# A change to a kernel

A Trainium2 kernel in Tile. Each change is traced through the code before it is run; then its result is given, and at the end why.

## The inputs

From the reference program:

~~~python
D_MODEL = 1024
BATCH = 1
SEQ = 1024
DEPTH = 1
CTX_LEN = 256
GRID_W = 64
A_CHUNK = 2 * GRID_W
A_WIDTH = D_MODEL
A_GROUPS = 8
A_GROUP_DIM = A_WIDTH // A_GROUPS
GLA_HEADS = 4
GLA_DK = D_MODEL // 2
GLA_DV = D_MODEL
GLA_HEAD_K = GLA_DK // GLA_HEADS
GLA_HEAD_V = GLA_DV // GLA_HEADS
GLA_GATE_RANK = 16
GLA_TAU = 16.0
GLA_CHUNK = 64
N_EXPERTS = 16
N_EXPERT_GROUPS = 4
EXPERTS_PER_GROUP = N_EXPERTS // N_EXPERT_GROUPS
TOP_K = 2
D_EXPERT = 3 * D_MODEL // 2
MOE_BLOCK = 128
EPS = 1e-6
IN_SIZES = (2 * A_WIDTH, GLA_DK, GLA_DK, GLA_DV, GLA_DV, GLA_GATE_RANK, GLA_GATE_RANK, 2 * D_MODEL)
IN_COLS = sum(IN_SIZES)
kernel_name = "hybrid_gmlp_gla_moe_diffusion_block"
_drawn_inputs = setup_inputs
def setup_inputs(seed: int = 0) -> dict:
    key = jax.random.key(seed)
    ks = iter(jax.random.split(key, 32))
    nrm = lambda shape, std: jax.random.normal(next(ks), shape, jnp.float32) * std
    L = DEPTH
    return {
        "x": nrm((BATCH, SEQ, D_MODEL), 1.0),
        "c": nrm((BATCH, D_MODEL), 1.0),
        "ctx": nrm((BATCH, CTX_LEN, D_MODEL), 1.0),
        "c_ctx": nrm((D_MODEL,), 1.0),
        "w_mod": nrm((L, D_MODEL, 6 * D_MODEL), 0.5 * D_MODEL ** -0.5),
        "b_mod": nrm((L, 6 * D_MODEL), 0.01),
        "g_norm1": 1.0 + nrm((L, D_MODEL), 0.01),
        "g_norm2": 1.0 + nrm((L, D_MODEL), 0.01),
        "w_in": nrm((L, D_MODEL, IN_COLS), D_MODEL ** -0.5),
        "w_gate2": nrm((L, 2, GLA_GATE_RANK, GLA_DK), GLA_GATE_RANK ** -0.5),
        "b_gate2": nrm((L, 2, GLA_DK), 0.1),
        "gla_norm_g": 1.0 + nrm((L, GLA_DV), 0.01),
        "sgu_ln_g": 1.0 + nrm((L, A_WIDTH), 0.01),
        "sgu_ln_b": nrm((L, A_WIDTH), 0.01),
        "sgu_w": nrm((L, A_GROUPS, A_CHUNK, A_CHUNK), A_CHUNK ** -0.5),
        "sgu_b": 1.0 + nrm((L, A_GROUPS, A_CHUNK), 0.01),
        "w_branch_a": nrm((L, A_WIDTH, D_MODEL), A_WIDTH ** -0.5),
        "w_branch_b": nrm((L, GLA_DV, D_MODEL), GLA_DV ** -0.5),
        "b_branch": nrm((L, 2 * D_MODEL), 0.01),
        "w_out": nrm((L, D_MODEL, D_MODEL), D_MODEL ** -0.5),
        "w_router": nrm((D_MODEL, N_EXPERTS), D_MODEL ** -0.5),
        "b_router": nrm((N_EXPERTS,), 0.01),
        "w_exp_gate": nrm((L, N_EXPERTS, D_MODEL, D_EXPERT), D_MODEL ** -0.5),
        "w_exp_up": nrm((L, N_EXPERTS, D_MODEL, D_EXPERT), D_MODEL ** -0.5),
        "w_exp_down": nrm((L, N_EXPERTS, D_EXPERT, D_MODEL), D_EXPERT ** -0.5),
        "g_final": 1.0 + nrm((D_MODEL,), 0.01),
    }
def setup_inputs(seed=0):
    import zlib
    import numpy as np
    out = dict(_drawn_inputs(seed))
    spreads = {}
    factors = {'ctx': 3.81,
     'c_ctx': 5.384,
     'g_norm1': 5.775,
     'g_norm2': 18.203,
     'b_gate2': 4.632,
     'gla_norm_g': 99.708,
     'sgu_ln_g': 94.17,
     'sgu_ln_b': 92.332,
     'sgu_b': 64.0,
     'b_branch': 28.855,
     'b_router': 33.769,
     'g_final': 168.021}
    for name, (base, spread) in spreads.items():
        noise = np.random.default_rng([zlib.crc32(name.encode()), seed]).standard_normal(out[name].shape)
        drawn = base * np.exp(spread * noise) if base else spread * noise
        out[name] = __import__('jax').numpy.asarray(drawn.astype(out[name].dtype))
    for name, factor in factors.items():
        out[name] = (out[name] * factor).astype(out[name].dtype)
    return out
~~~

## The kernel

This version passes the check below. Parts that the changes do not touch are left out, as marked.

~~~python
import numpy as np
import concourse.bacc as bacc
import concourse.bass as bass
import concourse.tile as tile
from concourse import bass_utils, mybir
F32 = mybir.dt.float32
F32R = mybir.dt.float32r
BF16 = mybir.dt.bfloat16
I32 = mybir.dt.int32
U32 = mybir.dt.uint32
AF = mybir.ActivationFunctionType
ALU = mybir.AluOpType
# ... lines 13 to 16 left out
S = 1024
D = 1024
CT = 256
E = 16
# ... lines 21 to 31 left out
FIRST = "x1 i w0 x2 q0 w1 w2 q1 w3 w4 w5 w6 w7".split()
STEPS = """N1 C10 M0 C11 C12 P0 C13 N2 W36 L3 C20 C21 S0 Q0 M1 C22 C23 P1 G00 Q1 M2 G01 P2 Q2 M3 G02 P3 S1 Q3 M4 G03 P4 G10 G11 Q4 M5 G12 P5 G13 F Q5 M6
G04 G14 P6 L4 Q6 M7 G05 P7 G15 N3 Q7 D3 G06 G16 G07 G17 N4"""
ROWS = False
GA, SIDE = 1, (2, 2, 2, 2, 2, 2, 2, 2)
VORD = [2, 3, 4, 5, 0, 1, 6, 7, 8, 9]
AHEAD = 10
PC = [(0, 1, 2), (3,), (4,), (5, 6, 7)]
XAP = True
# ... lines 41 to 47 stand in the diff
C_C, C_CC, C_G1, C_BB, C_BM, C_GLA, C_LNG = 0, 8, 16, 24, 40, 56, 64
N_COLS = 72
W_CHUNKS = ([("v", 3072 + 264 * i, 264) for i in range(4)]
            + [("k", 2560 + 256 * i, 256) for i in range(2)]
            + [("q", 2048 + 256 * i, 256) for i in range(2)]
            + [("r", 4096 + 256 * i, 256) for i in range(4)]
            + [("gb", 6176 + 256 * i, 256) for i in range(4)]
# ... lines 55 to 64 left out
def constants():
# ... lines 66 to 74 left out
    i = np.concatenate([
        (s % 64) <= t64, (s % 64) >= t64,
        2 * (s + 128 * (np.arange(16) // 2)[None, :]) + (np.arange(16) % 2)[None, :],
        np.broadcast_to(2 * (S + np.arange(CAP) % TRASH)[:, None], (CAP, 16)).reshape(128, 144),
# ... lines 79 to 87 left out
    sl = np.zeros((128, 4, 16), np.float32)
    sl[:, 0] = RANK
    sl[:, 1] = 128 + 32 * np.array(UNITS)
    sl[:, 2] = 16.0 ** ((e - 1) % 5)
    sl[:, 3] = 15 - e + 65536 * (e == 0)
    c = np.arange(128)[None, :]
    z = np.concatenate([
        np.broadcast_to(16 * c, (128, 128)), 32 + 0 * s, 1 + 0 * s, -(S + s), S + s,
# ... lines 96 to 98 left out
    return f, i, g.reshape(128, 96), ((s - t) % 32 == 0).astype(np.float32), z, sl.reshape(128, 64)
# ... lines 100 to 103 left out
def lay_out(x, c, ctx, c_ctx, w_mod, b_mod, g_norm1, g_norm2, w_in, w_gate2, b_gate2, gla_norm_g, sgu_ln_g,
# ... lines 105 to 117 left out
    A["g2"] = np.repeat(f(np.asarray(g_norm2)[0].reshape(2, 4, 128)), 32, 1)
# ... lines 119 to 135 left out
    wgu = np.stack([w.reshape(E, 4, 2, 128, 3, 4, 128) for w in (wg, wu)], 6)
    A["w_gu"] = np.ascontiguousarray(wgu.transpose(0, 4, 1, 3, 2, 5, 6, 7).reshape(E, 12, 128, 2048))
    A["w_d"] = np.ascontiguousarray(wd.reshape(E, 6, 2, 128, D).transpose(0, 1, 3, 2, 4).reshape(E, 6, 128, 2048))
    A["kf"], A["ki"], A["kg"], A["k32"], A["kz"], A["ks"] = constants()
    return A
def body(tc, A, out):
    nc = tc.nc
    V, SC, PE, GP, SP = nc.vector, nc.scalar, nc.tensor, nc.gpsimd, nc.sync
    dr = tc.alloc_tile_pool(name="dr", bufs=1, space=DRAM)
    def scratch(shape, name, dt=F32):
        return dr.tile(list(shape), dt, name=name)
    kT_d = scratch((128, 4, S), "kT_d")
    qT_d = scratch((128, 4, S), "qT_d")
    v_d = scratch((S, 2, D), "v_d", F32R)
    vh_d = scratch((S, D), "vh_d")
    u_d = scratch((128, 8, S), "u_d")
    ma_d = scratch((128, 8, S), "ma_d")
    ga_d = scratch((128, 8, S), "ga_d")
    r_d = scratch((S, D), "r_d")
    gbl_d = scratch((128, 8, S), "gbl_d")
    o_d = scratch((S, D), "o_d")
# ... lines 157 to 159 left out
    x1_d = scratch((S + TRASH, D), "x1_d")
    h2_d = scratch((S + TRASH, 4 * QW), "h2_d")
    cp = tc.alloc_tile_pool(name="cp", bufs=1)
    ps = tc.alloc_tile_pool(name="ps", bufs=1, space=PSUM)
# ... lines 164 to 166 left out
    def ax(name="ax"):
        return ps.tile([128, 512], F32, name=name, tag="ax", bufs=AXB)
    kf = cp.tile([128, 384], F32, name="kf")
    ident, ones, rankm = (kf[:, 128 * i:128 * i + 128] for i in range(3))
    cols = cp.tile([128, N_COLS], F32, name="cols")
    SP.dma_start(cols, A["cols"])
    mods = cp.tile([128, 2, 16], F32, name="mods")
# ... lines 174 to 180 stand in the diff
    def rstd(dst, ssum, n, scale, pool):
        m = pool.tile([128, n], F32, name="rs_m", bufs=3)
        V.tensor_scalar(m, ssum, scale, EPS, op0=ALU.mult, op1=ALU.add)
        y = pool.tile([128, n], F32, name="rs_y", bufs=3)
        t = pool.tile([128, n], F32, name="rs_t", bufs=3)
        V.tensor_scalar(t.bitcast(I32), m.bitcast(I32), 1, None, op0=ALU.logical_shift_right)
        V.tensor_scalar(y.bitcast(I32), t.bitcast(I32), -1, 0x5F3759DF, op0=ALU.mult, op1=ALU.add)
        for i in range(3):
            V.tensor_mul(t, y, y)
            V.scalar_tensor_tensor(t, t, -0.5, m, op0=ALU.mult, op1=ALU.mult)
            V.scalar_tensor_tensor(dst if i == 2 else y, t, 1.5, y, op0=ALU.add, op1=ALU.mult)
    hp = tc.alloc_tile_pool(name="hp", bufs=1)
    WMAX = 8 * 264
    off = {}
    o0 = 0
    for ch in W_CHUNKS:
        off.setdefault(ch[0], []).append((o0, ch[2]))
        o0 += 8 * ch[2]
    def split(raw, n, k, hi_pool, tag="w"):
        wh = hi_pool.tile([128, WMAX], F32R, name="wh", tag="wh", bufs=2)
        wl = hi_pool.tile([128, WMAX], F32R, name="wl", tag="wl", bufs=2)
        SC.activation(wh[:, :n], raw[:, :n], AF.Copy)
        V.tensor_sub(wl[:, :n], raw[:, :n], wh[:, :n].bitcast(F32))
        w = n // k
        return (wh[:, :n].rearrange("p (k n) -> p k n", k=k), wl[:, :n].rearrange("p (k n) -> p k n", k=k))
# ... lines 206 to 212 left out
    def gemm(acc, Wst, Wmv, kk):
        n, tot = 0, 3 * kk
        for k in range(kk):
            for a, b in ((0, 0), (0, 1), (1, 0)):
                end = PE.matmul(acc, Wst[a](k), Wmv[b](k), start=n == 0, stop=n == tot - 1)
                n += 1
        return end
# ... lines 220 to 222 left out
    gp = tc.alloc_tile_pool(name="gp", bufs=1)
    lrT = gp.tile([98, CT + S], F32R, name="lrT")
    cx = tc.alloc_tile_pool(name="cx", bufs=1)
    ctx_kT = cx.tile([128, 4, CT], F32, name="ctx_kT")
    ctx_v = cx.tile([128, 2, 2, D], F32R, name="ctx_v")
    xp = tc.alloc_tile_pool(name="xp", bufs=1)
    wp = tc.alloc_tile_pool(name="wp", bufs=2, side="right", reuse_waits="tile")
    x0 = tc.alloc_tile_pool(name="x0", bufs=1, side="right")
    H = (lambda t0, tn: tuple(lambda k, a=a: a[:, k, t0 % 512:t0 % 512 + tn] for a in hx[t0 // 512]))
    HC = (lambda t0, tn: (lambda k: hch[:, k, t0:t0 + tn], lambda k: hcl[:, k, t0:t0 + tn]))
    W_ = (lambda w, c0, cn: (lambda k: w[0][:, k, c0:c0 + cn], lambda k: w[1][:, k, c0:c0 + cn]))
    def value_tile(j, w, i):
# ... lines 235 to 237 left out
        end = gemm(p[:, :264], src(t0, 128), W_(w, 0, 264), 8)
# ... lines 239 to 242 left out
        if i >= 2:
            GP.dma_start(v_d[t0:t0 + 128, :, cs], s)
        if j == 3:
            lr = tv.tile([128, 3, 32], F32, name="lr", bufs=4)
            V.tensor_copy(lr, p[:, None, 232:264].to_broadcast([128, 3, 32]))
            lrs.append((lr, i))
            if len(lrs) > 2:
                with tc.issue_after(end.ins):
                    low_rank(*lrs.pop(0))
    lrs = []
    def low_rank(lr, i):
        pt = ax()
        PE.transpose(pt[0:96, 0:128], lr.rearrange("p a b -> p (a b)"), ident)
        ts = slice(128 * i, 128 * i + 128)
        SC.activation(lrT[0:96, ts], pt[0:96, 0:128], AF.Copy)
        V.tensor_sub(lrT[32:64, ts], pt[32:64, 0:128], lrT[32:64, ts].bitcast(F32))
    silp = x0.tile([128, 8, 32], F32, name="silp")
    GP.memset(silp, 0.0)
    SC.activation(sil.rearrange("p k j -> p j k"), cols[:, 0:16].rearrange("p (j k) -> p j k", j=2), AF.Silu)
    GP.tensor_copy(silp[:, :, 0:2], sil)
# ... lines 263 to 269 left out
    def normed_rows(m):
        st = x0.tile([128, 2, 2], F32, name="st", bufs=2)
        for j in range(2):
            sq = x0.tile([128, D], BF16, name="sq", bufs=1)
            SC.activation(sq, xs_[m][j], AF.Square, accum_out=st[:, 0, j:j + 1])
        rstd(st[:, 1, :], st[:, 0, :], 2, 1.0 / D, x0)
        for j in range(2):
            if m in SCS:
                SC.activation(xs_[m][j], xs_[m][j], AF.Copy, scale=st[:, 1, j:j + 1])
            else:
                V.tensor_scalar(xs_[m][j], xs_[m][j], st[:, 1, j:j + 1], None, op0=ALU.mult)
    def turned(m, k0):
        xt = xs_[m]
        p = mm("xnt")
        for k in range(2):
            for j in range(2):
                c = 128 * (k0 + k)
                PE.transpose(p[:, 256 * k + 128 * j:256 * k + 128 * j + 128], xt[j][:, c:c + 128], ident)
        return p.rearrange("p (k t) -> p k t", k=2)
    def modulate(m):
        s = int(m == 0)
        hi, lo = (hch, hcl) if m == 0 else (a[:, :, 256 * (1 - m % 2):256 * (2 - m % 2)] for a in hx[(m - 1) // 2])
        for k0 in range(0, 8, 2):
            p = turned(m, k0)
            t = x0.tile([128, 2, 256], F32, name="t", bufs=2)
            for k in range(2):
                c = k0 + k
                if k in MODS:
                    SC.activation(t[:, k], p[:, k], AF.Identity, scale=mods[:, s, 8 + c:9 + c], bias=mods[:, s, c:c + 1])
                else:
                    V.tensor_scalar(t[:, k], p[:, k], mods[:, s, 8 + c:9 + c], mods[:, s, c:c + 1], op0=ALU.mult,
                                    op1=ALU.add)
            SC.activation(hi[:, k0:k0 + 2], t, AF.Copy)
            V.tensor_sub(lo[:, k0:k0 + 2], t, hi[:, k0:k0 + 2].bitcast(F32))
# ... lines 304 to 316 left out
    def mod_block(c):
# ... lines 318 to 321 left out
        for k in range(8):
            q = 32 * (k % 4)
            PE.matmul(p[q:q + 32, 0:256], silp[:, k, :], w[:, k, :], start=k < 4, stop=k >= 4, tile_position=(0, q))
# ... lines 325 to 327 left out
    def mod_cols(c):
        row, p = mrow[c], mm("modt")
        for u in range(2):
            PE.matmul(p[:, 2 * u:2 * u + 2], row[:, 128 * u:128 * u + 128], pick, start=True, stop=True)
# ... lines 332 to 335 left out
        V.tensor_scalar(mods[:, :, 8 + c], mods[:, :, 8 + c], 1.0, cols[:, C_G1 + c:C_G1 + c + 1], op0=ALU.add,
                        op1=ALU.mult)
# ... lines 338 to 353 left out
    GP.memset(junk, 0.0)
    def warm(n):
        p = ps.tile([128, 512], F32, name="warm", tag="gt", bufs=1)
        for _ in range(n):
            PE.matmul(p[:, 0:256], junk[:, 0:128], junk, start=True, stop=True)
# ... lines 359 to 364 left out
    def copied(m, k0):
        dst = raw[k0 // 4][:, k0 % 4:k0 % 4 + 2, 256 * m - 256:256 * m]
        if k0 % 4:
            SC.activation(dst, turned(m, k0), AF.Copy)
        else:
            V.tensor_copy(dst, turned(m, k0))
    def q_mod(c):
        r = raw[c // 4][:, c % 4]
        hi, lo = (a[:, c] for a in hx[0])
        V.tensor_scalar(r, r, mods[:, 0, 8 + c:9 + c], mods[:, 0, c:c + 1], op0=ALU.mult, op1=ALU.add)
        SC.activation(hi, r, AF.Copy)
        V.tensor_sub(lo, r, hi.bitcast(F32))
    def q_split(j):
        r = wraws[j]
        wh, wl = (wp.tile([128, WMAX], F32R, name=t, tag=t, bufs=2) for t in ("wh", "wl"))
        for h in range(2):
            hs = slice(1024 * h, 1024 * h + 1024)
            SC.activation(wh[:, hs], r[:, hs], AF.Copy)
            V.tensor_sub(wl[:, hs], r[:, hs], wh[:, hs].bitcast(F32))
        wq_[j] = tuple(a[:, 0:2048].rearrange("p (k n) -> p k n", k=8) for a in (wh, wl))
    def q_part(j, c):
        hi, lo = (a[:, c] for a in hx[0])
        for i in range(2):
            wh, wl = (w[:, c, 128 * i:128 * i + 128] for w in wq_[j])
            for n, (a, b) in enumerate(((wh, hi), (wl, hi), (wh, lo))):
                PE.matmul(accs[2 * j + i], a, b, start=c + n == 0, stop=(c, n) == (7, 2))
    def q_out(p, cc, t0):
        s = x0.tile([128, 512], F32, name="ks", bufs=2)
        SC.activation(s, p, AF.Copy, scale=128.0 ** -0.5)
# ... lines 394 to 436 left out
    tv = tc.alloc_tile_pool(name="tv", bufs=1, reuse_waits="tile")
    t1 = tc.alloc_tile_pool(name="t1", bufs=1, reuse_waits="tile")
    def mod_chunk(n):
        acc = t1.tile([128, 512], F32, name="macc", bufs=2)
# ... lines 441 to 522 left out
    sp = tc.alloc_tile_pool(name="sp", bufs=1, side="right", reuse_waits="tile")
# ... lines 524 to 549 left out
        SC.activation(l, l, AF.Exp, scale=-1.0)
        SC.activation(l, l, AF.Ln, bias=1.0)
        V.scalar_tensor_tensor(l, p, 0.0, l, op0=ALU.min, op1=ALU.subtract)
        r = l if d == 0 else l[:, ::-1]
        V.tensor_tensor_scan(r, starts, r, 0.0, op0=ALU.mult, op1=ALU.add)
        return la
    def gla_block(d, t0, kT, v, qT, pool, at=None, mk=None):
        f = d
        sec = 1 - f
        last = 63 if d == 0 else 0
# ... lines 560 to 581 left out
        if qT is not None:
# ... lines 583 to 587 left out
            pa = ax("att")
# ... lines 589 to 619 left out
    t1 = tc.alloc_tile_pool(name="t1", bufs=1, reuse_waits="tile")
# ... lines 621 to 623 left out
    side, ends = [], []
# ... lines 625 to 658 left out
    t1 = tc.alloc_tile_pool(name="t1", bufs=1, reuse_waits="tile")
    mk = sp.tile([128, 2, 64], I32, name="mk")
    SP.dma_start(mk.rearrange("p a b -> p (a b)"), A["ki"][:, 0:128])
    at = [sp.tile([128, 4, 128], F32, name=f"at{d}") for d in range(2)]
# ... lines 663 to 676 left out
    for i in range(8):
        for d in range(2):
# ... lines 679 to 701 left out
            ss = t1.tile([128, 8], F32, name="ss", bufs=2)
# ... lines 703 to 725 left out
    ps = tc.alloc_tile_pool(name="ps1", bufs=1, space=PSUM, reuse_waits="tile")
    MMB, AXB = 5, 3
    t1 = tc.alloc_tile_pool(name="t1", bufs=1, reuse_waits="tile")
# ... lines 729 to 747 left out
    zp = tc.alloc_tile_pool(name="zp", bufs=1, side="right", reuse_waits="tile")
    t2 = tc.alloc_tile_pool(name="t2", bufs=1, side="right", reuse_waits="tile")
# ... lines 750 to 797 left out
    t3 = tc.alloc_tile_pool(name="t3", bufs=1, reuse_waits="tile")
# ... lines 799 to 807 left out
    for j in range(4):
        w = wload(A["w_a"][j], 2048, 8)
        for cc in range(2):
            c = 2 * j + cc
            for t0 in (0, 512):
# ... lines 813 to 815 left out
                g0 = t3.tile([128, 512], F32, name="g0", bufs=2)
# ... lines 817 to 821 left out
    mt1, mt0 = (tc.alloc_tile_pool(name=f"mt{i}", bufs=1, side="right", reuse_waits="tile") for i in (1, 0))
    mT = [[mt.tile([128, 4, 8, 128], F32R, name=f"m{x}") for x in range(2)] for mt in (mt0, mt1)]
    GB = (lambda j: (lambda k: gbh[j][:, k, :], lambda k: gbl[j][:, k, :]))
    for j in range(4):
        w = wload(A["w_b"][j], 2048, 8)
        for cc in range(2):
            c = 2 * j + cc
            for th in range(2):
# ... lines 830 to 832 left out
                g0 = t3.tile([128, 512], F32, name="g0", bufs=2)
# ... lines 834 to 850 left out
    t1 = tc.alloc_tile_pool(name="t1", bufs=1, reuse_waits="tile")
    wo = []
    for j in range(4):
# ... lines 854 to 857 left out
        else:
            wh = t1.tile([128, 8, 256], F32R, name=f"woh{j}")
            wl = t1.tile([128, 8, 256], F32R, name=f"wol{j}")
# ... lines 861 to 886 left out
    def out_gemm(i, p, pieces):
        for n in pieces:
            q, k0 = n // 2, 4 * (n % 2)
# ... lines 890 to 894 left out
    def fetch(i):
        xt = t1.tile([128, D], F32, name="xt", bufs=2)
        SP.dma_start(xt, A["x"][128 * i:128 * i + 128])
        x1 = t1.tile([128, D], F32, name="x1", bufs=2)
        xa = t1.tile([128, D], F32, name="xa", bufs=1)
        h2 = t1.tile([128, 4, QW], F32, name="h2", bufs=2)
        ss = t1.tile([128, 4], F32, name="ss", bufs=2)
        R = t1.tile([128, 9, 16], F32, name="R", bufs=3)
        T = t1.tile([128, 24], F32, name="T", bufs=3)
        st_[i] = xt, x1, xa, h2, ss, R, T
    def residual(i, h, p):
        xt, x1, xa, h2, ss, _, _ = st_[i]
        hs = slice(512 * h, 512 * h + 512)
        V.tensor_mul(x1[:, hs], p, gt1[:, hs])
        end = V.tensor_add(x1[:, hs], x1[:, hs], xt[:, hs])
        SC.activation(h2[:, 2 * h:2 * h + 2, 0:256], x1[:, hs].rearrange("p (a b) -> p a b", a=2), AF.Square,
                      accum_out=ss[:, h:h + 1])
# ... lines 912 to 915 left out
    def turned_rows(i, h, hT):
        x1 = st_[i][1]
# ... lines 918 to 921 left out
    def second_rstd(i):
        ss = st_[i][4]
        V.tensor_add(ss[:, 2:3], ss[:, 0:1], ss[:, 1:2])
        rstd(ss[:, 3:4], ss[:, 2:3], 1, 1.0 / D, t1)
    def second_norm(i, last=False):
        xt, x1, xa, h2, ss, _, _ = st_[i]
        for h in range(2):
            if last:
                hs = slice(512 * h, 512 * h + 512)
                scaled = SC.activation(xa[:, hs], xa[:, hs], AF.Copy, scale=ss[:, 3:4])
                end = GP.tensor_add(h2[:, 2 * h:2 * h + 2, 0:256], xa[:, hs].rearrange("p (a b) -> p a b", a=2),
# ... lines 933 to 938 left out
    def logits(hT, last=False):
# ... lines 940 to 953 left out
    def choose(i, p):
        _, _, _, h2, ss, R, T = st_[i]
# ... lines 956 to 958 left out
        SC.activation(pr, L, AF.Exp, bias=T[:, 0:1])
# ... lines 960 to 969 left out
    def choose_in_group(i):
        _, _, _, h2, ss, R, T = st_[i]
# ... lines 972 to 987 left out
    def finish(i):
# ... lines 989 to 991 left out
        GP.memset(h2[:, :, 258:QW], 0.0)
        V.tensor_scalar(h2[:, :, 256:258], T[:, None, 8:10].to_broadcast([128, 4, 2]), T[:, 6:7], None, op0=ALU.mult)
        SC.dma_start(h2_d[128 * i:128 * i + 128], h2.rearrange("p h c -> p (h c)"))
    def place(i):
        _, _, _, _, _, R, T = st_[i]
        t16 = R[:, 5, :]
        p = ax("pos")
        PE.matmul(p[:, 0:16], ones, cum, start=True, stop=False)
        PE.matmul(p[:, 0:16], rankm, t16, start=False, stop=True)
        ts = R[:, 7, :]
        oh1, oh2, t16, u16 = (R[:, q, :] for q in range(3, 7))
        V.scalar_tensor_tensor(ts, p[:, 0:16], 16.0, kg[:, 0, :], op0=ALU.mult, op1=ALU.add)
        own_row(i)
        V.tensor_add(cum, cum, t16)
        for j, oh in ((0, oh1), (1, oh2)):
            V.scalar_tensor_tensor(u16, oh, 1.0, ts, op0=ALU.mult, op1=ALU.mult, accum_out=T[:, 20 + j:21 + j])
        tix[i] = cp.tile([128, 2], I32, name="tix", bufs=2)
        placed.append(V.tensor_copy(tix[i], T[:, 20:22]))
    def own_row(i):
        R = st_[i][5]
        V.tensor_scalar(own[:, i, :], kz[:, 0:128], R[:, 7, 0:1], R[:, 5, 0:1], op0=ALU.is_equal, op1=ALU.mult)
        V.tensor_copy(tri[:, i, 3:4], R[:, 4, 0:1])
    def own_rows():
        p = ax("own")
        for i in range(8):
            PE.matmul(p[:, 0:4], own[:, i, :], tri[:, i, :], start=i == 0, stop=i == 7)
        f = t1.tile([128, 4], F32, name="f3")
# ... lines 1019 to 1023 left out
        placed.append(V.tensor_copy(tk0, f[:, 0:1]))
        V.tensor_copy(ch0, f[:, 3:4])
    def scatter(i):
        for j in range(2):
            st = GP.indirect_dma_start(out=tab, out_offset=bass.IndirectOffsetOnAxis(ap=tix[i][:, j:j + 1], axis=0),
                                       in_=tok[:, 2 * i + j:2 * i + j + 1], in_offset=None)
            for o in scat:
                tc.declare_no_dep(st.ins, o.ins, reason="each entry of the table is written once")
            scat.append(st)
    order = [(e, n, i) for e in range(E) for n, k in (("w_gu", 12), ("w_d", 6)) for i in range(k)]
    pages = []
    used = [0, 0]
    def page_tile(shape):
        n = used[0] % 10
        used[0] += 1
        if n < 2:
            return wp.tile(shape, F32, name="praw", tag="wraw", bufs=2)
        if n < 6:
            return wq.tile(shape, F32, name="raw", bufs=4)
        return wp.tile(shape, F32, name="praw", tag=("wh", "wl")[n % 2], bufs=2)
# ... lines 1044 to 1047 left out
    def load():
        e, n, i = order.pop(0)
        raw = page_tile([128, 2048])
        pages.append([raw, None])
# ... lines 1052 to 1064 left out
    def page():
        raw_pages(1)
        hl = part(0)
        pages.pop(0)
        return tuple(hl[:, j, :].rearrange("p (k n) -> p k n", k=2) for j in range(2))
    for i in range(8):
# ... lines 1071 to 1073 left out
        if i == 4:
            mt0.release()
            wq = tc.alloc_tile_pool(name="wq", bufs=1, side="right", reuse_waits="tile")
# ... lines 1077 to 1094 left out
        end = residual(i, 1, p[1])
# ... lines 1096 to 1110 left out
    with tc.issue_after(end.ins):
# ... lines 1112 to 1118 left out
    with tc.issue_after(nt.ins):
# ... lines 1120 to 1123 left out
    PE.matmul(p[:, 0:16], ones, cum, start=True, stop=True)
    with tc.issue_after(placed[-1].ins):
# ... lines 1126 to 1128 left out
    ep_ = tc.alloc_tile_pool(name="ep", bufs=1, reuse_waits="tile")
    ps = tc.alloc_tile_pool(name="ps2", bufs=1, space=PSUM, reuse_waits="tile")
    def pt(name, tag, bufs):
        return ps.tile([128, 512], F32, name=name, tag=tag, bufs=bufs)
    h2_quarter = h2_d.rearrange("t (g c) -> (t g) c", g=4)
    def gather(dst, src, idx):
        return GP.indirect_dma_start(out=dst, out_offset=None, in_=src,
# ... lines 1136 to 1144 left out
    with tc.issue_after(counted.ins), tc.issue_after(scaled.ins):
# ... lines 1146 to 1150 left out
    with tc.issue_after(first_xa[1].ins):
# ... lines 1152 to 1161 left out
    tkA, chA, tkB, chB = tks[:, 0], chs[:, 0], tks[:, 1:3], chs[:, 1:3]
# ... lines 1163 to 1165 left out
    def places():
        X = mybir.AxisListType.X
        sq = [128, 16, 16]
        key = ep_.tile([128, 16], F32, name="key")
        V.scalar_tensor_tensor(key, cf, 16.0, ks[:, 3], op0=ALU.mult, op1=ALU.add)
        w = ep_.tile(sq, F32, name="w16")
        V.tensor_tensor(w, key[:, None, :].to_broadcast(sq), key[:, :, None].to_broadcast(sq), op=ALU.is_gt)
        rank = ep_.tile([128, 16], F32, name="rank")
        V.tensor_reduce(rank, w, axis=X, op=ALU.add)
        sel = ep_.tile(sq, F32, name="sel", tag="sel")
        V.tensor_tensor(sel, ks[:, 0, :, None].to_broadcast(sq), rank[:, None, :].to_broadcast(sq), op=ALU.is_equal)
        f = ep_.tile([128, 5, 16], F32, name="fi")
        V.tensor_copy(f[:, 0:3], ids)
        V.tensor_scalar(f[:, 3], ks[:, 3], -1.0, 15.0, op0=ALU.mult, op1=ALU.add)
# ... lines 1180 to 1182 left out
        for i in (3, 0, 1, 2, 4):
            V.tensor_tensor(w, sel, f[:, i, None, :].to_broadcast(sq), op=ALU.mult)
# ... lines 1185 to 1191 left out
        V.tensor_scalar(tks, ids, 1, None, op0=ALU.logical_shift_right)
        V.tensor_scalar(tkB, tkB, 4, quarter, op0=ALU.mult, op1=ALU.add)
        V.tensor_scalar(chs, ids, 1, None, op0=ALU.bitwise_and)
# ... lines 1195 to 1201 left out
    ep_.tile([128, 24], F32, name="pad_e")
    zf = ep_.tile([128, 512], F32, name="zf", tag="fq", bufs=FQB)
# ... lines 1204 to 1206 left out
    xbT = ep_.tile([128, 2, 2, 128], F32, name="xbT")
    aah = ep_.tile([128, 12, 128], F32R, name="aah")
    aal = ep_.tile([128, 12, 128], F32R, name="aal")
    abT = ep_.tile([128, 3, 2, 128], F32, name="abT")
    g2A = ep_.tile([128, 2, 512], F32, name="g2A")
    SP.dma_start(g2A, mod_d[6:8][None].to_broadcast([128, 2, 512]))
    g2B = ep_.tile([128, 256], F32, name="g2B")
# ... lines 1214 to 1226 stand in the diff
            PE.matmul(acc, zz[:, 0:128], zz, start=True, stop=False)
        for i, w in enumerate(pgs):
            for j in range(n):
                for k in range(2):
                    stop = last and (i, j, k) == (len(pgs) - 1, n - 1, 1)
                    for g in range(4):
                        end = PE.matmul(acc[32 * g:32 * g + 32, 256 * j:256 * j + 256], st(j, k0 + 2 * i + k),
                                        w[:, k, 256 * g:256 * g + 256], start=n == 1 and first and (i, k) == (0, 0),
                                        stop=stop, tile_position=(0, 32 * g))
        return end
# ... lines 1237 to 1241 left out
    def prep_a(e, xa, ga, ch):
        if e == 0:
            for _ in range(10 - AHEAD):
                tc.add_manual_dep(load().ins, ga.ins.name, SYNC, reason="the rows go first")
        for h in range(2):
            p = pt("xat", "pt", 2)
            for k in range(4):
                PE.transpose(p[:, 128 * k:128 * k + 128], xa[:, 2 * h + k // 2, 128 * (k % 2):128 * (k % 2) + 128],
# ... lines 1250 to 1252 left out
    def prep_b(e, xb, ch):
# ... lines 1254 to 1256 left out
        p = pt("xbt", "pt", 2)
        for k in range(2 * n):
            PE.transpose(p[:, 128 * k:128 * k + 128], xb[:, k // 2, 128 * (k % 2):128 * (k % 2) + 128], ident)
        SC.activation(xbT[:, 0:n].rearrange("p j h t -> p (j h t)"), p[:, 0:256 * n], AF.Copy)
        return [(xb[:, j, :], ch(j)) for j in range(n)]
    def gathered(e):
        return gather_rows(tkA[:, e:e + 1]), gather_b(e, lambda j: tkB[:, j, e:e + 1])[0]
    def prep(e, rows_a, rows_b):
        return prep_a(e, *rows_a, chA[:, e:e + 1]), prep_b(e, rows_b, lambda j: chB[:, j, e:e + 1])
    def split_a(p, hi, lo):
        pv = p.rearrange("p (k t) -> p k t", t=128)
        SC.activation(hi, pv, AF.Copy)
        V.tensor_sub(lo, pv, hi.bitcast(F32))
    def put(rows, idx, dst, others=(), after=()):
        st = GP.indirect_dma_start(out=dst, out_offset=bass.IndirectOffsetOnAxis(ap=idx, axis=0), in_=rows,
                                   in_offset=None, compute_op=ALU.add)
        for o in others:
            tc.declare_no_dep(st.ins, o.ins, reason="the blocks of an expert have no token in common")
        for o in after:
            tc.add_manual_dep(st.ins, o.ins.name, SYNC, reason="sums into the same rows")
        return st
    def overflow_block(e, b, row):
        q = tc.alloc_tile_pool(name="ov", bufs=1)
        qp = tc.alloc_tile_pool(name="ovp", bufs=1, space=PSUM)
# ... lines 1281 to 1284 left out
        V.tensor_scalar(tk, idx, 1, None, op0=ALU.logical_shift_right)
        x = q.tile([128, 4, QW], F32, name="x")
        GP.indirect_dma_start(out=x.rearrange("p h c -> p (h c)"), out_offset=None, in_=h2_d,
                              in_offset=bass.IndirectOffsetOnAxis(ap=tk, axis=0))
        ch = q.tile([128, 1], I32, name="ch")
        V.tensor_scalar(ch, idx, 1, None, op0=ALU.bitwise_and)
# ... lines 1291 to 1293 left out
        g2 = q.tile([128, 2, 512], F32, name="g2")
        SP.dma_start(g2, mod_d[6:8][None].to_broadcast([128, 2, 512]))
        def turned(src, n, name):
            dst = q.tile([128, n, 128], F32, name=name)
            for k in range(n):
                p = qp.tile([128, 128], F32, name="p", bufs=2)
                PE.transpose(p, src(k), ident)
                SC.activation(dst[:, k, :], p, AF.Copy)
            return dst
        def product(xT, w, kp):
            p = [qp.tile([128, 512], F32, name=f"acc{h}", bufs=2) for h in range(2)]
            for i in range(kp[1]):
# ... lines 1306 to 1308 left out
                for j in range(2):
                    for h in range(2):
                        PE.matmul(p[h], xT[:, 2 * i + j, :], raw[:, j, 512 * h:512 * h + 512],
# ... lines 1312 to 1315 left out
        for c in range(3):
            for h, p in enumerate(product(xT, A["w_gu"], (4 * c, 4))):
                s = a[:, 4 * c + 2 * h:4 * c + 2 * h + 2, :]
                pv = p.rearrange("p (g u n) -> p g u n", g=2, u=2)
                SC.activation(s, pv[:, :, 0], AF.Silu)
                V.tensor_mul(s, s, pv[:, :, 1])
        aT = turned(lambda k: a[:, k, :], 12, "aT")
        y = q.tile([128, D], F32, name="y")
        for h, p in enumerate(product(aT, A["w_d"], (0, 6))):
            V.scalar_tensor_tensor(y[:, 512 * h:512 * h + 512], p, wt, g2[:, h, :], op0=ALU.mult, op1=ALU.mult)
        put(y, tk, x1_d)
        qp.release()
        q.release()
    XA, AA = (xah, xal), (aah, aal)
    def xb_(j, k):
        return xbT[:, j, k % 2, 32 * (k // 2):32 * (k // 2) + 32]
    def ab_(j, k):
        return abT[:, k // 4, j, 32 * (k % 4):32 * (k % 4) + 32]
    fx = {}
    def rows_of(a, i):
        return a[256 * i:256 * i + 256].rearrange("(j p) c -> p j c", j=2)
    def fetched(i, pool=None):
# ... lines 1338 to 1352 stand in the diff
            SP.dma_start(tile_[32 * g:32 * g + 32],
                         bass.AP(tensor=a.tensor, offset=a.offset + r0 + 256 * g, ap=[[0, 32], [1, 256]]))
    def put_out(rows, idx, dst, top, others=()):
        st = GP.indirect_dma_start(out=dst, out_offset=bass.IndirectOffsetOnAxis(ap=idx, axis=0), in_=rows,
                                   in_offset=None, bounds_check=top, oob_is_err=False)
# ... lines 1358 to 1364 stand in the diff
                gf = ep_.tile([128, D], F32, name="gf")
                bcast("rows", 2 * D, D, gf)
                xg = ep_.tile([128, D], F32, name="xg", tag="xa", bufs=1)
                gather(xg, x1_d, tkA[:, E - 1:E])
                gq = ep_.tile([128, 256], F32, name="gq", tag="sel")
                quarters(2 * D, gq)
                k32 = ep_.tile([128, 128], F32, name="k32")
                SP.dma_start(k32, A["k32"])
                xq = ep_.tile([128, 2, 256], F32, name="xq", tag="xb", bufs=1)
                for j in range(UNITS[E - 1]):
                    gather(xq[:, j], x1_quarter, tkB[:, j, E - 1:E])
# ... lines 1376 to 1382 stand in the diff
    before = []
    def turned_a(c, sas, sb_, U, behind):
        with tc.issue_after(behind.ins):
            p = pt("aat", "pt", 2)
            for k in range(4):
                PE.transpose(p[:, 128 * k:128 * k + 128], sas[k // 2][:, k % 2, :], ident)
            split_a(p, aah[:, 4 * c:4 * c + 4, :], aal[:, 4 * c:4 * c + 4, :])
            if U:
                p = pt("abt", "pt", 2)
                for j in range(U):
                    PE.transpose(p[:, 128 * j:128 * j + 128], sb_[:, j, :], ident)
                SC.activation(abT[:, c, 0:U].rearrange("p j t -> p (j t)"), p[:, 0:128 * U], AF.Copy)
    for e in range(E):
        U = UNITS[e]
        left = None
        for c in range(3):
            pa, pb = [pt(f"pa{h}", "pa", 4) for h in range(2)], pt("pb", "pb", 2) if U else None
            if U:
                end = block_b(U, pb, xb_, 0, raw_pages(4), True, True)
                if left:
                    turned_a(*left, end)
            for k in range(4):
                end = block_a(pa, XA, 2 * k, page(), k == 0, k == 3)
                if k == 0 and left and not U:
                    turned_a(*left, end)
            if U:
                sb_ = ep_.tile([128, 2, 128], F32, name="sb_", bufs=2)
                pv = pb.rearrange("p (j u n) -> p j u n", j=2, u=2)[:, 0:U]
                SC.activation(sb_[:, 0:U], pv[:, :, 0], AF.Silu)
                V.tensor_mul(sb_[:, 0:U], sb_[:, 0:U], pv[:, :, 1])
            sas = []
# ... lines 1414 to 1420 stand in the diff
            if c == 0:
                (xw, cw), xbw = wAB
                with tc.issue_after(mul.ins):
                    wAB_ = weight(xw, cw, "wA"), [weight(*xbw[j], f"wB{j}") for j in range(U)]
# ... lines 1425 to 1467 stand in the diff
            if last:
                V.tensor_add(xg[:, hs], xg[:, hs], ya[:, hs])
                SC.activation(sq[:, hs], xg[:, hs], AF.Square, accum_out=sl[:, 4 + h:5 + h])
        if last:
            V.tensor_add(sl[:, 6:7], sl[:, 4:5], sl[:, 5:6])
            rstd(sl[:, 7:8], sl[:, 6:7], 1, 1.0 / D, ep_)
            V.scalar_tensor_tensor(xg, xg, sl[:, 7:8], gf, op0=ALU.mult, op1=ALU.mult)
            put_out(xg, tkA[:, e:e + 1], out, S - 1, ends)
        if last:
            break
        st = [put(ya, tkA[:, e:e + 1], x1_d, (), before)]
        for j in range(U):
            st.append(put(yb[:, j], tkB[:, j, e:e + 1], x1_quarter, st, before))
        before = st
# ... lines 1482 to 1486 left out
    with tc.If(any_more > 0):
        put(ya, tkA[:, E - 1:E], x1_d)
        for j in range(UNITS[E - 1]):
            put(yb[:, j], tkB[:, j, E - 1:E], x1_quarter)
        flat = more.rearrange("o b e -> o (b e)")
        with tc.For_i(0, E, 1) as e:
            with tc.For_i(0, 7, 1) as b:
                on = nc.values_load(flat[0:1, bass.ds(b * 16 + e, 1)], min_val=0, max_val=1)
                with tc.If(on > 0):
                    at_ = nc.values_load(flat[0:1, bass.ds(e + 112, 1)], min_val=0, max_val=15)
# ... lines 1497 to 1504 stand in the diff
    rp.release()
    cp.release()
    dr.release()
def kernel(**inputs):
    A = lay_out(**{k: np.asarray(v) for k, v in inputs.items()})
    nc = bacc.Bacc("TRN2", target_bir_lowering=False, num_devices=1)
    arrays, aps = {}, {}
# ... lines 1512 to 1514 left out
    out = nc.dram_tensor("out_0_dram", (S, D), F32, kind="ExternalOutput").ap()
# ... lines 1516 to 1518 left out
    return r.results[0]["out_0_dram"].reshape(1, S, D)
~~~

## The check

Each version is built for the chip and then run in the instruction-level simulator with its race detector on. The run must end, and the outputs must be finite and agree with the reference within bounds. A version can fail by a data race, a semaphore race, a deadlock, NaN or inf, wrong values, a read of memory that it has not written, or a refusal by the build. The simulator fills memory that was never written with NaN and refuses most reads of bytes that still belong to an earlier tile. Tile gives a tile its slot at its first write; tiles of one tag take their slots in the order in which the code first writes them, while other ready work may be reordered; a deadlock over slots is found when the kernel is built.

## Change 1, to the kernel above

~~~diff
--- before.py
+++ after.py
@@ -41,7 +41,7 @@
 FQB = 1
 EPX = 1
 FOLD = 2
-TAIL = dict(g0=["f0", "f1"], g1=["g", "f2", "f3"], g2=["n0", "n1"], d0=["n2"], d2=["n3"])
+TAIL = dict(g0=["f0", "f1"], g1=["g", "f2", "f3", "n0"], g2=["n2"])
 QW = 260
 RANK = (0, 2, 10, 3, 11, 4, 12, 5, 13, 6, 14, 7, 15, 8, 9, 1)
 UNITS = tuple(0 if r == 0 else 2 if r == 1 else 1 if r < 10 else 0 for r in RANK)
@@ -174,7 +174,7 @@
     sil = cp.tile([128, 8, 2], F32, name="sil")
     cp.tile([128, 16], F32, name="pad_l")
     rp = tc.alloc_tile_pool(name="rp", bufs=1, side="right")
-    rp.tile([128, 24], F32, name="pad_r")
+    rp.tile([128, 56], F32, name="pad_r")
     def bcast(key, r0, n, tile_, eng=None):
         a = A["rows"]
         (eng or SP).dma_start(tile_, bass.AP(tensor=a.tensor, offset=a.offset + r0, ap=[[0, 128], [1, n]]))
@@ -1214,13 +1214,13 @@
     for g in range(4):
         SP.dma_start(g2B[32 * g:32 * g + 32],
                      mod_d[6 + g // 2:7 + g // 2, 256 * (g % 2):256 * (g % 2) + 256].to_broadcast([32, 256]))
-    def block_a(acc, st, k0, pg, start, stop):
+    def block_a(acc, st, k0, pg, start, stop, in_turn=False):
         wh, wl = pg
-        for k in range(2):
-            for n, (x, w) in enumerate(((0, wh), (0, wl), (1, wh))):
-                for h in range(2):
-                    end = PE.matmul(acc[h], st[x][:, k0 + k, :], w[:, k, 512 * h:512 * h + 512],
-                                    start=start and (k, n) == (0, 0), stop=stop and (k, n) == (1, 2))
+        steps = [(h, k, n) for k in range(2) for n in range(3) for h in range(2)]
+        for h, k, n in sorted(steps) if in_turn else steps:
+            x, w = ((0, wh), (0, wl), (1, wh))[n]
+            end = PE.matmul(acc[h], st[x][:, k0 + k, :], w[:, k, 512 * h:512 * h + 512],
+                            start=start and (k, n) == (0, 0), stop=stop and (k, n) == (1, 2))
         return end
     def block_b(n, acc, st, k0, pgs, first, last):
         if n > 1 and first:
@@ -1338,15 +1338,16 @@
         fx[i] = (pool or ep_).tile([128, 2, D], F32, name="fx") if pool or i < EPX else page_tile([128, 2, D])
         GP.dma_start(fx[i], rows_of(x1_d, i))
     def normed(i, gf):
-        x1 = fx[i]
         sq = ep_.tile([128, D], BF16, name="fq", bufs=FQB)
-        ss = ep_.tile([128, 2, 2], F32, name="fs", bufs=2)
-        for j in range(2):
-            SC.activation(sq, x1[:, j], AF.Square, accum_out=ss[:, 0, j:j + 1])
-        rstd(ss[:, 1], ss[:, 0], 2, 1.0 / D, ep_)
-        for j in range(2):
-            V.scalar_tensor_tensor(x1[:, j], x1[:, j], ss[:, 1, j:j + 1], gf, op0=ALU.mult, op1=ALU.mult)
-        GP.dma_start(rows_of(out, i), x1)
+        ss = ep_.tile([128, 2, 4], F32, name="fs", bufs=2)
+        tiles = [fx[i + n // 2][:, n % 2] for n in range(4)]
+        for n, x1 in enumerate(tiles):
+            SC.activation(sq, x1, AF.Square, accum_out=ss[:, 0, n:n + 1])
+        rstd(ss[:, 1], ss[:, 0], 4, 1.0 / D, ep_)
+        for n, x1 in enumerate(tiles):
+            V.scalar_tensor_tensor(x1, x1, ss[:, 1, n:n + 1], gf, op0=ALU.mult, op1=ALU.mult)
+            if n % 2:
+                GP.dma_start(rows_of(out, i + n // 2), fx[i + n // 2])
     def quarters(r0, tile_):
         a = A["rows"]
         for g in range(4):
@@ -1358,7 +1359,7 @@
         for o in others:
             tc.declare_no_dep(st.ins, o.ins, reason="the blocks of an expert have no token in common")
         return st
-    def tail(at):
+    def tail(at, act, mul):
         nonlocal gf, gq, xg, xq, k32
         for n in TAIL.get(at, ()):
             if n == "g":
@@ -1376,7 +1377,8 @@
             elif n[0] == "f":
                 fetched(int(n[1]))
             else:
-                normed(int(n[1]), gf)
+                with tc.issue_after(act.ins), tc.issue_after(mul.ins):
+                    normed(int(n[1]), gf)
     gf = gq = xg = xq = k32 = None
     out_quarter = out.rearrange("t (g c) -> (t g) c", g=4)
     wAB = prep_a(0, *first_xa, ch0), []
@@ -1414,7 +1416,7 @@
             for h in range(2):
                 sa = ep_.tile([128, 2, 128], F32, name="sa", bufs=4)
                 pv = pa[h].rearrange("p (g u n) -> p g u n", g=2, u=2)
-                SC.activation(sa, pv[:, :, 0], AF.Silu)
+                act = SC.activation(sa, pv[:, :, 0], AF.Silu)
                 mul = V.tensor_mul(sa, sa, pv[:, :, 1])
                 sas.append(sa)
             left = c, sas, sb_ if U else None, U
@@ -1425,43 +1427,45 @@
                     if e == 0:
                         places()
             if e + 1 == E:
-                tail(f"g{c}")
+                tail(f"g{c}", act, mul)
             elif c == 1:
                 nxt = gathered(e + 1)
         pa, pb = [pt(f"pa{h}", "pa", 4) for h in range(2)], pt("pb", "pb", 2) if U else None
+        last = e + 1 == E
+        wA, wB = wAB_
+        ya = ep_.tile([128, D], F32, name="ya", bufs=2)
+        yb = ep_.tile([128, 2, 256], F32, name="yb", bufs=2)
         for i in range(0, 6, 3):
             if U:
                 end = block_b(U, pb, ab_, 2 * i, raw_pages(3), i == 0, i == 3)
                 if i == 0:
                     turned_a(*left, end)
-            if i == 3 and e + 1 < E:
+            if i == 3 and not last:
                 wAB = prep(e + 1, *nxt)
+            if i == 3 and last:
+                sl = ep_.tile([128, 16], F32, name="sl")
+                sq = ep_.tile([128, D], BF16, name="fq", bufs=FQB)
+                for j in range(U):
+                    V.scalar_tensor_tensor(yb[:, j], pb[:, 256 * j:256 * j + 256], wB[j], g2B, op0=ALU.mult,
+                                           op1=ALU.mult)
+                    V.tensor_add(xq[:, j], xq[:, j], yb[:, j])
+                    SC.activation(sq[:, 256 * j:256 * j + 256], xq[:, j], AF.Square, accum_out=sl[:, 8 + j:9 + j])
             for k in range(i, i + 3):
-                end = block_a(pa, AA, 2 * k, page(), k == 0, k == 5)
+                end = block_a(pa, AA, 2 * k, page(), k == 0, k == 5, last and k == 5)
                 if k == 0 and not U:
                     turned_a(*left, end)
-                if e + 1 == E and k % 2:
-                    tail(f"d{k - 1}")
-        ya = ep_.tile([128, D], F32, name="ya", bufs=2)
-        yb = ep_.tile([128, 2, 256], F32, name="yb", bufs=2)
-        last = e + 1 == E
-        wA, wB = wAB_
-        if last:
-            sl = ep_.tile([128, 16], F32, name="sl")
-            sq = ep_.tile([128, D], BF16, name="fq", bufs=FQB)
-        for j in range(U):
+                if last and k == 4:
+                    p = pt("sums", "pt", 2)
+                    with tc.issue_after(end.ins):
+                        PE.matmul(p[:, 0:U], k32, sl[:, 8:8 + U], start=True, stop=True)
+                    rstd(sl[:, 10:10 + U], p[:, 0:U], U, 1.0 / D, ep_)
+                    ends = []
+                    for j in range(U):
+                        V.scalar_tensor_tensor(xq[:, j], xq[:, j], sl[:, 10 + j:11 + j], gq, op0=ALU.mult,
+                                               op1=ALU.mult)
+                        ends.append(put_out(xq[:, j], tkB[:, j, e:e + 1], out_quarter, 4 * S - 1, ends))
+        for j in range(0 if last else U):
             V.scalar_tensor_tensor(yb[:, j], pb[:, 256 * j:256 * j + 256], wB[j], g2B, op0=ALU.mult, op1=ALU.mult)
-            if last:
-                V.tensor_add(xq[:, j], xq[:, j], yb[:, j])
-                SC.activation(sq[:, 256 * j:256 * j + 256], xq[:, j], AF.Square, accum_out=sl[:, 8 + j:9 + j])
-        if last:
-            p = pt("sums", "pt", 2)
-            PE.matmul(p[:, 0:U], k32, sl[:, 8:8 + U], start=True, stop=True)
-            rstd(sl[:, 10:10 + U], p[:, 0:U], U, 1.0 / D, ep_)
-            ends = []
-            for j in range(U):
-                V.scalar_tensor_tensor(xq[:, j], xq[:, j], sl[:, 10 + j:11 + j], gq, op0=ALU.mult, op1=ALU.mult)
-                ends.append(put_out(xq[:, j], tkB[:, j, e:e + 1], out_quarter, 4 * S - 1, ends))
         for h in range(2):
             hs = slice(512 * h, 512 * h + 512)
             V.scalar_tensor_tensor(ya[:, hs], pa[h], wA, g2A[:, h, :], op0=ALU.mult, op1=ALU.mult)
@@ -1497,8 +1501,9 @@
                     row = nc.values_load(flat[0:1, bass.ds(e + 128, 1)], min_val=128, max_val=192)
                     overflow_block(at_, b, row)
         np_ = tc.alloc_tile_pool(name="np", bufs=1)
-        for t in range(4):
-            fetched(t, np_)
+        for t in range(0, 4, 2):
+            for i in range(t, t + 2):
+                fetched(i, np_)
             normed(t, gf)
         np_.release()
     ep_.release()
~~~

### Trace

**Step 1. Hunks in order.**
- TAIL: `n0` moves to g1, `n2` to g2; the d0 and d2 entries and `n1`, `n3` go.
- `pad_r`: 24 to 56 floats, 96 to 224 bytes per partition in pool `rp`.
- `block_a`: new `in_turn` argument; loop rewritten over (h, k, n); touches `pa` banks.
- `normed(i, gf)`: handles `fx[i]` and `fx[i+1]`; `fs` becomes [128,2,4]; rstd with n = 4.
- `tail(at, act, mul)`: normed is wrapped in two `issue_after`.
- Call sites: `act` is named; `ya`, `yb`, `last`, `wA`, `wB` move up.
- Last expert: the `xq` work moves to i == 3, `sums` and `put_out` to k == 4.
- `any_more` branch: two `fetched(i, np_)`, then one `normed(t, gf)`.

**Step 2. block_a order.** Does sorting break an accumulation? Unsorted steps run (h0,k0,n0), (h1,k0,n0), (h0,k0,n1) and so on, as before. Sorted, they run six for h=0, then six for h=1. `in_turn` is true only at `last and k == 5`, where `start` is false. Each h gets its stop at (1,2), which is the final step of that h in both orders. The two h are separate `pa` tiles in separate banks, so no `first_mm` clears the other's bits (the Trainium skill, PSUM). Closed by `stop=stop and (k, n) == (1, 2)`.

**Step 3. U for the last expert.** RANK[15] is 1, so UNITS[15] = 2 and U = 2. At i == 3, `block_b(..., i == 3)` has just emitted the last matmuls on `pb`, and only then does `scalar_tensor_tensor(yb[:, j], pb[...], wB[j], g2B)` read it. wB comes from `wAB_`, set at c == 0. `xq` and `gq` are set in tail g1 at `n == "g"`. All are written before this read. One PSUM tensor input per VectorE instruction: `pb` only, while wB and g2B are taken as SBUF. Legal.

**Step 4. sums.** The matmul reads `sl[:, 8:10]`, written by the two Square accumulators at i == 3. `k32` is loaded at g1. `p` has tag `pt` with 2 slots; the earlier `aat`/`abt` tiles are read in `turned_a` and then free. `rstd` reads `p[:, 0:U]` with one PSUM input. `ends` is bound before the later `put_out(xg, ..., ends)`. `sl[:, 4:8]` is separate from columns 8 to 11. Nothing fails here.

**Step 5. Output order.** Can the early `put_out` to `out_quarter` be overwritten by the whole-row DMAs of `normed`? normed(0) is at g1 and normed(2) at g2, both earlier in code than k == 4, and only members of `ends` are declared independent. The DRAM write-after-write edge from the `rows_of(out, ...)` DMAs stays. Closed by `for o in others: tc.declare_no_dep(...)`, whose list holds only `ends`.

**Step 6. fx in the main path.** At g0, f0 takes the single `ep_` `fx` slot (`i < EPX`, EPX = 1) and f1 takes a page tile. At g1, f2 and f3 take page tiles, then normed(0) uses fx[0] and fx[1]. Four distinct buffers: one in `ep_` and three page slots. Pages consumed through c=0 are 274 and through c=1 are 278. If loading keeps ten ahead (the load lines are left out), fx[1] follows tile 274, consumed in c=1 before normed(0); fx[2] and fx[3] are tiles 289 and 290, reusing 279 and 280, consumed within c=2 before normed(2) at g2. The `issue_after` on act and mul only points to earlier instructions. No cycle is seen.

**Step 7. fq tag, FQB = 1.** First writes run: normed(0) sq, normed(2) sq, then the last expert's sq at i == 3. Each earlier one is finished by its own four Squares. Nothing makes an earlier one wait for a later one.

**Step 8. rstd n = 4.** `rs_m`, `rs_y`, `rs_t` grow from 8 to 16 bytes, and `fs` from 16 to 32, before padding. With `pad_r` that is small growth; the total cannot be formed from the printed lines.

**Step 9. any_more branch.** `np_ = tc.alloc_tile_pool(name="np", bufs=1)`. For t = 0 the code emits:
- `fetched(0, np_)`: `(pool or ep_).tile([128, 2, D], F32, name="fx")`, no tag, no bufs, then a DMA write.
- `fetched(1, np_)`: same name, same pool, then a DMA write.
- `normed(0, gf)`: reads both.

Do the two tiles have separate slots? Without a tag, the name serves as the tag. The code relies on this: tiles such as `at{d}`, `woh{j}`, `acc{h}` are live together under distinct names, and others repeat a name and carry bufs, as in `name="rs_m", bufs=3`. The pool has bufs = 1, so `fx` has one slot of 8192 bytes.

**Step 10. Follow the slot.** fx[0] takes the slot at its DMA write. The DMA writing fx[1] needs that slot, so it waits for the release of fx[0], which depends on all of fx[0]'s accessors. Besides its own load DMA, these are the Squares for n = 0, 1, the two `scalar_tensor_tensor(x1, x1, ss[:, 1, n:n + 1], gf)`, and the output DMA. The scaling reads `ss[:, 1]`, made by `rstd(ss[:, 1], ss[:, 0], 4, ...)`, which reads all four columns of `ss[:, 0]`. Columns 2 and 3 come from Squares over fx[1], and those need fx[1]'s DMA. The chain closes: fx[1] write, release of fx[0], scale of fx[0], rstd, Square of fx[1], fx[1] write.

Before the change, each turn was fetched(t) then normed(t) on one tile, so the slot was free at the next turn. In the new version t = 0 already closes the ring; t = 2 would too.

**Step 11. Does the runtime condition excuse it?** The branch sits in `with tc.If(any_more > 0):`. Its body is scheduled when the kernel is built, whatever `any_more` is on the test inputs. Slots are assigned there too, so the cycle is met at build. Reordering of ready work does not help, since every edge is a data or slot edge.

**Step 12. Weighing.** Steps 2 to 7 show no fault in the main path, and the space growth is small. The finding of step 10 is certain on every schedule and is met at the build, before any simulated access. The forecast is a deadlock over the single `fx` slot of pool `np`.

Verdict before the run: it deadlocks (chance of passing: 4 in 100).

### Result

The version deadlocked.

~~~text
DeadlockException: Deadlock detected!
Tile fx_19826 (needed by I-19827, InstDMACopy from kernel.py::1339) is waiting for a slot of tag 'fx' (without tag= or offset=, a tile's tag is its name) of pool 'np' (bufs=1); all of that tag's slots are held by fx_19824.
If the tiles on a line above must be live at the same time, raise bufs= for their tag or give some of them another tag.
  line 1521, in kernel: with tile.TileContext(nc) as tc:
~~~

## Trying a fix

Steps 9 and 10 found this fault. In the message, `fx_19826` is the tile of `fetched(1, np_)`, written by `I-19827`, and `fx_19824`, of `fetched(0, np_)`, holds the only `fx` slot of pool `np` (bufs=1). The paired `normed(t, gf)` needs both tiles live, so the pool has to supply two slots.

~~~diff
--- before.py
+++ after.py
@@ -1501,5 +1501,5 @@
                     row = nc.values_load(flat[0:1, bass.ds(e + 128, 1)], min_val=128, max_val=192)
                     overflow_block(at_, b, row)
-        np_ = tc.alloc_tile_pool(name="np", bufs=1)
+        np_ = tc.alloc_tile_pool(name="np", bufs=2)
         for t in range(0, 4, 2):
             for i in range(t, t + 2):
~~~

Each pair gets two slots, and the next pair waits only for uses that end without it. Pool `np` grows from 8192 to 16384 bytes per partition. The printed tiles `x`, `g2`, `y` and `aT` of pool `ov`, opened inside the same branch over `ep_` and released earlier, already take 18496, so space should hold. The remaining risk is a data or semaphore race in the moved last-expert work, which the build failure kept from being simulated. Chance of passing: 88 in 100.

The patched version passed the check.

The pass confirms that two `fx` slots in pool `np` let the build finish and that the version passes the check; the patched version was not run on a chip. The patch cures the fault, adds no order and keeps the whole change. It gives up 8192 more bytes per partition while `np` is open. The printed lines do not show whether the run entered the `any_more` branch. A `bufs=2` on the pool case of the tile in `fetched` would be another place.

## Why change 1 failed

The rule comes from the message: a tile without `tag=` or `offset=` has its name as tag, and tiles of one tag that must be live together need as many slots. The kernel before the change opened the same pool with one slot, but it called `fetched(t, np_)` and `normed(t, gf)` on one tile per turn. Nothing in a turn needed the next tile, so the slot came free.

On a chip. The build stops while the instructions are being ordered, so no program exists and nothing reaches a chip.

The trace in hindsight. The trace's forecast was right. Steps 9 to 11 decided it, and the message confirms the tag, the pool and its slot count. It does not print the index of either tile; that follows from the order of the calls.

Step 7 is incomplete: its list "First writes run: normed(0) sq, normed(2) sq" omits `zf`, which also has `tag="fq"`, and the calls of `normed` in the branch. Its conclusion is not contradicted.

Step 6 recounts correctly: 15 × 18 + 4 = 274, then 278. It rested on left-out load lines. The pass of the patched version settles the doubts on page slots and the space left open in step 8. The race that the try's forecast kept open in the moved last-expert work did not show, and no second fault appeared.

To carry over. When a change makes one computation span two tiles that were handled one per turn, check at every caller, including rarely taken branches, how many slots the tile's tag has in that caller's pool.
